# A change to a kernel

A Trainium2 kernel in raw Bass. Each change is traced through the code before it is run; then its result is given, and at the end why.

## The inputs

From the reference program:

~~~python
D_MODEL = 1024
BATCH = 1
SEQ = 512
DEPTH = 1
MEM_LEN = 256
NSA_HEADS = 8
NSA_HEAD_DIM = 64
NSA_KV_GROUPS = 2
NSA_HEADS_PER_GROUP = NSA_HEADS // NSA_KV_GROUPS
NSA_WIDTH = NSA_HEADS * NSA_HEAD_DIM
KV_WIDTH = NSA_KV_GROUPS * NSA_HEAD_DIM
NSA_GATE_WIDTH = NSA_HEADS * 3
CMP_BLOCK = 32
CMP_STRIDE = 16
CMP_HIDDEN = 256
SLC_BLOCK = 64
SLC_TOPN = 16
WINDOW = 512
Q_BLOCK = 128
FORCE_BONUS = 1e4
GMLP_WIDTH = 512
GMLP_GROUPS = 4
GMLP_GROUP_DIM = GMLP_WIDTH // GMLP_GROUPS
GMLP_CHUNK = 128
N_BRANCHES = 2
IN_SPLITS = (NSA_WIDTH, KV_WIDTH, KV_WIDTH, KV_WIDTH, KV_WIDTH, KV_WIDTH, KV_WIDTH,
             NSA_GATE_WIDTH, GMLP_WIDTH, GMLP_WIDTH, N_BRANCHES * D_MODEL)
IN_PROJ_WIDTH = NSA_WIDTH + 6 * KV_WIDTH + NSA_GATE_WIDTH + 2 * GMLP_WIDTH + N_BRANCHES * D_MODEL
XATTN_HEADS = 4
XATTN_HEAD_DIM = D_MODEL // XATTN_HEADS
PEER_HEADS = 8
PEER_KEYS = 128
PEER_EXPERTS = PEER_KEYS * PEER_KEYS
PEER_QUERY_DIM = 256
PEER_HALF = PEER_QUERY_DIM // 2
~~~

The reference program's inputs, by name, type and shape:

~~~text
x: float32 [1, 512, 1024]
mem: float32 [1, 256, 1024]
g_mix: float32 [1024]
w_in: float32 [1024, 4376]
cmp_pe_k: float32 [32, 64]
cmp_w1_k: float32 [2048, 256]
cmp_b1_k: float32 [256]
cmp_w2_k: float32 [256, 64]
cmp_pe_v: float32 [32, 64]
cmp_w1_v: float32 [2048, 256]
cmp_b1_v: float32 [256]
cmp_w2_v: float32 [256, 64]
gmlp_ln_g: float32 [512]
gmlp_ln_b: float32 [512]
gmlp_ws: float32 [4, 128, 128]
gmlp_bs: float32 [4, 128]
w_nsa_out: float32 [512, 1024]
w_gmlp_out: float32 [512, 1024]
w_mix_out: float32 [1024, 1024]
g_xattn: float32 [1024]
g_mem: float32 [1024]
w_xq: float32 [1024, 1024]
w_xkv: float32 [1024, 2048]
w_xo: float32 [1024, 1024]
g_peer: float32 [1024]
w_peer_q: float32 [1024, 2048]
peer_sub_keys: float32 [8, 2, 128, 128]
peer_u: float32 [16384, 1024]
peer_v: float32 [16384, 1024]
g_final: float32 [1024]
~~~

## The kernel

This version passes the check below. Parts that the changes do not touch are left out, as marked.

~~~python
import numpy as np
from contextlib import ExitStack
import concourse.bass as bass
from concourse import mybir
F32 = mybir.dt.float32
U32 = mybir.dt.uint32
ALU = mybir.AluOpType
ACT = mybir.ActivationFunctionType
AX = mybir.AxisListType
P = 128
S = 512
D = 1024
NT = S // P
KD = D // P
MEM = 256
NM = MEM // P
HEADS, DK, GROUPS = 8, 64, 2
BLOCK, STRIDE = 32, 16
NCMP = S // STRIDE - BLOCK // STRIDE + 1
HID = 256
GW = 512
XH, XD = 4, 256
PH, TOPK, KEYS = 8, 16, 128
EPS = 1e-6
NEG = -1e30
TINY = 1e-30
DK_SCALE = DK ** -0.5
XD_SCALE = XD ** -0.5
CHUNKS = [(0, 1), (1, NT - 1)]
N1 = NT - 1
PICKS0 = PH
GE = 4
NG = TOPK // GE
UG, VG = 4, 2
GE0 = 2
NG0 = TOPK // GE0
UG0, VG0 = 3, 2
ALL0 = PH * NG0
BESIDE_FROM, BESIDE_GROUPS = 2, 62
PROJECT_AT, SCORES_AT, TOPK_AT = 1, 3, 4
NSLOT = 4
def chunk_panels(ch):
    out = []
    for c in range(KD):
        if c % 4 == 0:
            out += [((ch, "nsa_out", c // 4), 0), ((ch, "gmlp_out", c // 4), 1)]
        out.append(((ch, "merge", c), 2 + c % 2))
    rest = [(ch, "mix", j) for j in range(4)] + [(ch, "xq", j) for j in range(4)] + [(ch, "xo", j) for j in range(4)]
    return out + [(p, i % NSLOT) for i, p in enumerate(rest)]
PRE = ([("q", j) for j in range(2)] + [("kvc", j) for j in range(2)] + [("kT",), ("vsw",)] +
       [("v", j) for j in range(2)] + [("w1k", j) for j in range(2)] + [("w1v", j) for j in range(2)] +
       [("u", j) for j in range(2)] + [("xkv", j) for j in range(8)])
PANELS = [(p, (i + 2) % NSLOT) for i, p in enumerate(PRE)] + chunk_panels(0) + chunk_panels(1)
def source_panel(name):
    if not isinstance(name[0], int):
        return PRE.index(name)
    _, key, j = name
    first = {"nsa_out": 0, "gmlp_out": 2, "merge": 4, "mix": 12, "xq": 16, "xo": 20}[key]
    return len(PRE) + first + j
def last_result(panel):
    if isinstance(panel[0], int):
        ch, key, j = panel
        n = CHUNKS[ch][1]
        return {"nsa_out": ("m1", ch, 4 * j + 3), "gmlp_out": ("m1", ch, 4 * j + 3), "merge": ("m1", ch, j),
                "mix": ("mix", ch, j // 2, n - 1), "xq": ("xqt", ch, 2 * j + 1), "xo": ("xo", ch, j // 2, n - 1)}[key]
    key, j = panel[0], panel[1] if len(panel) > 1 else 0
    return {"q": ("q", 2 * j + 1), "kvc": ("kvc", 2 * j + 1), "kT": ("kw",), "vsw": ("vsw", NT - 1),
            "v": ("v", NT - 1), "w1k": ("hid", 0), "w1v": ("hid", 1), "u": ("u", 2 * j + 1),
            "xkv": ("xk", 2 * j + 1) if j < 4 else ("xv", (j - 4) // 2, NM - 1)}[key]
def slot_turns():
    seen, last, out = [0] * NSLOT, [None] * NSLOT, {}
    for name, s in PANELS:
        out[name] = (s, seen[s], last[s])
        seen[s] += 1
        last[s] = name
    return out
NORMS = ([("mix", t) for t in range(NT)] + [("mem", t) for t in range(NM)] +
         [(k, t) for t0, n in CHUNKS for k in "xp" for t in range(t0, t0 + n)])
def items(ch):
    n = CHUNKS[ch][1]
    out = [("y", c) for c in range(KD)]
    out += [it for i in range(n) for it in (("mix", 0, i), ("mix", 1, i), ("nx", i))] + [("nx", n)]
    out += [("xq", c) for c in range(KD)] + [("xa", e) for e in range(XH * n + 3)]
    return out + [it for i in range(n) for it in (("xo", 0, i), ("xo", 1, i), ("np", i))] + [("np", n)]
def item_results(ch, item):
    k, i = item[0], item[1]
    t0, n = CHUNKS[ch]
    if k == "y":
        return [(r, ch, i) for r in ("a", "b", "m0", "m1")]
    if k in ("mix", "xo"):
        return [(k, ch, i, item[2])]
    if k in ("nx", "np"):
        if i == 0:
            return []
        m = NORMS.index((k[1], t0 + i - 1))
        return [("turn", m, 0), ("turn", m, 1)]
    if k == "xq":
        return [("xqt", ch, i)]
    out = [("xs", ch, i)] if i < XH * n else []
    if i >= 3 and (i - 3) % n == n - 1:
        out += [("xot", ch, (i - 3) // n, 0), ("xot", ch, (i - 3) // n, 1)]
    if 2 <= i < XH * n + 2:
        out.append(("xpt", ch, i - 2))
    return out
def interleaved():
    cost = {"y": 11, "mix": 7, "nx": 3, "xq": 5, "xa": 3, "xo": 7, "np": 5, "q1": 5, "s1": 4, "t1": 12}
    seq = items(1) + [("q1", 0), ("q1", 1), ("s1", 0), ("s1", 1)] + [("t1", i) for i in range(N1)]
    total, done, out = sum(cost[i[0]] for i in seq), 0, [[] for _ in range(ALL0)]
    for it in seq:
        out[BESIDE_FROM + done * (BESIDE_GROUPS - BESIDE_FROM) // total].append(it)
        done += cost[it[0]]
    return out
def psum_turns():
    names = []
    for m in range(NT):
        names += [("turn", m, 0), ("turn", m, 1)]
    names += [("q", c) for c in range(4)] + [("kvc", c) for c in range(4)] + [("ks",), ("kw",)]
    names += [("vsw", t) for t in range(NT)] + [("gates",)] + [("v", t) for t in range(NT)]
    names += [("hid", 0), ("hid", 1)] + [("u", c) for c in range(4)]
    names += [n for m in range(NT, NT + NM) for n in (("turn", m, 0), ("turn", m, 1))]
    names += [n for it in FIRST for n in step_results(it)]
    out, last, used = {}, [None] * 8, [0] * 8
    beside = [n for it in items(1) for n in item_results(1, it)]
    for group, banks in ((names, 8), (beside, 6)):
        for i, n in enumerate(group):
            b = i % banks
            out[n] = (b, used[b], last[b])
            used[b] += 1
            last[b] = n
        if banks == 8:
            last_before = list(last)
    return out, last_before, last
def units():
    return [(t, br, h) for t in range(NT) for br in (1, 2) for h in range(HEADS)]
PT_LAG, O_LAG = 2, 4
def step_results(it):
    k, i = it[0], it[1]
    if k == "item":
        return item_results(0, it[1:])
    if k == "cmp":
        return [("kcmp",), ("vcmp",)]
    if k == "c":
        out = [("cs", i, 0), ("cs", i, 1)] if i < NT else []
        out += [("co", i - 2)] if i >= 2 else []
        return out + ([("cpt", i - 1, 0), ("cpt", i - 1, 1)] if 1 <= i <= NT else [])
    if k == "att":
        nu = len(units())
        return ([("s", i)] if i < nu else []) + ([("o", i - O_LAG)] if i >= O_LAG else []) + \
               ([("pt", i - PT_LAG)] if PT_LAG <= i < nu + PT_LAG else [])
    return [it]
def spread(a, b, cost):
    def price(it):
        return cost[it[1] if it[0] == "item" else it[0]]
    out, total_a, total_b = [], sum(map(price, a)), sum(map(price, b))
    a, b, done_a, done_b = list(a), list(b), 0, 0
    while a or b:
        if not b or (a and done_a * total_b <= done_b * total_a):
            done_a += price(a[0])
            out.append(a.pop(0))
        else:
            done_b += price(b[0])
            out.append(b.pop(0))
    return out
def first_part():
    cost = {"spatial": 1, "c": 1, "xk": 1, "xv": 2, "att": 2, "ot": 2, "y": 2, "mix": 2, "nx": 5, "xq": 1, "xa": 2,
            "xo": 2, "np": 5}
    n0 = len(units()) // NT + O_LAG
    out = [("cmp", 0)]
    out += spread([("spatial", t) for t in range(NT)] + [("c", i) for i in range(NT + 2)],
                  [("xk", c) for c in range(KD)], cost)
    out += spread([("att", i) for i in range(n0)], [("xv", j, t) for j in range(2) for t in range(NM)], cost)
    out += spread([("att", i) for i in range(n0, len(units()) + O_LAG)],
                  [("ot", 0)] + [("item",) + it for it in items(0)], cost)
    return out + [("ot", t) for t in range(1, NT)]
FIRST = first_part()
def at_least(eng, sem, value):
    if not isinstance(value, int) or value > 0:
        eng.wait_ge(sem, value)
def stand(eng, sem, value):
    at_least(eng, sem, value)
    if not isinstance(value, int):
        eng.nop(nofuse=True)
class Chain:
    def __init__(self, eng, sem):
        self.eng, self.sem, self.base, self.n = eng, sem, 0, 0
    def step(self, ins):
        ins.then_inc(self.sem, 1)
        self.n += 1
    def join(self, but=0):
        stand(self.eng, self.sem, self.base + self.n - but)
    def link(self, ins):
        self.step(ins)
        self.join()
def hybrid_block(nc, x, mem, gains, w_panels, w_gates, cmp_pe, cmp_b1, cmp_w2, ln_gb, ws_t, bs, peer_w,
                 peer_u, peer_v, out):
    ctx = ExitStack()
    with ctx:
        BASE = 16640
        def at(name, shape, kb, dt=F32):
            return nc.alloc_sbuf_tensor_at(name, shape, dt, offset=BASE + int(kb * 1024))
        ctx.enter_context(nc.sbuf_tensor("arena", [P, 52992], F32))
        h = at("h", [P, NT, D], 0)
        hnT = at("hnT", [P, KD, S], 16)
        hnX = [at("hnX0", [P, KD, P], 172), at("hnX1", [P, KD, N1 * P], 16)]
        W = [at(f"W{s}", [P, 2048], 40 + 8 * s) for s in range(NSLOT)]
        small_at = [32.0]
        def small(name, shape, dt=F32):
            n = (int(np.prod(shape[1:])) * 4 + 31) // 32 * 32
            v = at(name, shape, small_at[0], dt)
            small_at[0] += n / 1024
            assert small_at[0] <= 40
            return v
        ident = small("ident", [P, P])
        wg = small("wg", [P, KD, 24])
        gates = small("gates", [P, NT, 24])
        pe_sb = small("pe_sb", [P, 2, BLOCK // 2])
        b1_sb = small("b1_sb", [P, 2, 2])
        w2_sb = small("w2_sb", [P, 2, 2, DK])
        hid_kb = small_at[0]
        hidT = small("hidT", [P, 2, 2, GROUPS * NCMP])
        kcT = small("kcT", [P, NCMP])
        vc = small("vc", [NCMP, GROUPS, DK])
        cmask = small("cmask", [P, NT, NCMP])
        ckeep = small("ckeep", [P, NT, NCMP])
        ssq = small("ssq", [P, 20])
        rms = small("rms", [P, 20])
        rinv = small("rinv", [P, 20])
        vsum = small("vsum", [P, 4, NT])
        cst = small("cst", [P, 4, HEADS])
        rmax = small("rmax", [P, 64])
        nmax = small("nmax", [P, 64])
        rsum = small("rsum", [P, 64])
        coef = small("coef", [P, 64])
        xst = small("xst", [P, 4, XH * NT])
        eps_col = small("eps_col", [P, 1])
        iota16 = small("iota16", [P, TOPK])
        qT = at("qT", [P, 4, S], 72)
        ksT = at("ksT", [P, S], 80)
        kwT = at("kwT", [P, S], 82)
        vsw = at("vsw", [P, NT, 2, P], 84)
        blk = at("blk", [P, 2, BLOCK // 2, GROUPS, NCMP], 88)
        vn = at("vn", [P, NT, GW], 96)
        oT = at("oT", [P, 4, S], 104)
        uT = at("uT", [P, 4, S], 112)
        sm = at("sm", [P, 3, S], 120)
        pr = at("pr", [P, 4, S], 126)
        pt = at("pt", [P, 3, S], 178)
        yT = [at("yT0", [P, KD, P], 160), at("yT1", [P, KD, N1 * P], 124)]
        otok = at("otok", [P, NT, GW], 136)
        causal = at("causal", [P, 7 * P], 184)
        ln_sb = at("ln_sb", [P, 2, GW], 203)
        wsT = at("wsT", [P, 4, P], 134)
        bs_sb = at("bs_sb", [P, 4, P], 188)
        gv = at("gv", [P, GW], 176)
        xn = at("xn", [P, 2, D], 96)
        sg = [at("sg0", [P, 2, P], 164), at("sg1", [P, 2, N1 * P], 180)]
        gb = [at(f"gain{n}", [P, D], kb) for n, kb in enumerate((168, 172, 199, 203, 199))]
        xkT = at("xkT", [P, KD, MEM], 88)
        xv = at("xv", [P, NM, D], 144)
        xqT = [at("xqT0", [P, KD, P], 152), at("xqT1", [P, KD, N1 * P], 104)]
        xoT = [at("xoT0", [P, KD, P], 160), at("xoT1", [P, KD, N1 * P], 124)]
        mnT = at("mnT", [P, KD, MEM], 152)
        mtok = at("mtok", [P, NM, D], 160)
        xpT = [at("xpT0", [P, NM, P], 165), at("xpT1", [P, NM, N1 * P], 176)]
        xp = at("xp", [P, 2, MEM], 100)
        xpn = at("xpn", [P, 2, MEM], 102)
        hp0 = at("hp0", [P, D], 168)
        hp1 = at("hp1", [P, N1, D], 104)
        pw = at("pw", [P, KD + 1, 2 * KEYS], 190)
        eidx = at("eidx", [P, N1 + 2, TOPK], hid_kb, U32)
        row_no = at("row_no", [P, N1 + 2, TOPK], hid_kb + 0.3125, U32)
        gate = at("gate", [P, N1 + 2, TOPK], hid_kb + 0.625)
        sc_rest = at("sc_rest", [P, 2, KEYS], 185)
        cand = at("cand", [P, TOPK, TOPK], 186)
        cand_rest = at("cand_rest", [P, TOPK * TOPK], 187)
        hot = at("hot", [P, 2, TOPK, TOPK], 187)
        hv = at("hv", [P, 2, TOPK], 189)
        hi = at("hi", [P, 2, TOPK], 189.125, U32)
        hif = at("hif", [P, 2, TOPK], 189.25)
        ij = at("ij", [P, 2, TOPK], 189.375, U32)
        ijf = at("ijf", [P, 2, TOPK], 189.5)
        sel = at("sel", [P, 2, TOPK], 189.625)
        best = at("best", [P, TOPK], 189.75)
        pos = at("pos", [P, TOPK], 189.8125, U32)
        ex = at("ex", [P, TOPK], 189.875)
        pst = at("pst", [P, 4], 189.9375)
        dot = at("dot", [P, TOPK], hid_kb - 1)
        gel = at("gel", [P, TOPK], hid_kb - 1 + 0.0625)
        wgt = at("wgt", [P, TOPK], hid_kb - 1 + 0.125)
        U0 = [at(f"U0_{g}", [P, GE0, D], kb) for g, kb in enumerate((72, 80, 136))]
        V0 = at("V0", [P, VG0, GE0, D], 152)
        pq0 = at("pq0", [P, 2, P], 179)
        U1 = at("U1", [P, UG * GE, D], 40)
        V1 = [at(f"V1_{g}", [P, GE, D], kb) for g, kb in enumerate((136, 120))]
        pq1 = at("pq1", [P, 2, N1 * P], 176)
        scs = at("scs", [P, N1, 2, KEYS], 180)
        diag1 = at("diag1", [P, 2, GE, P], 152)
        bank = ctx.enter_context(nc.psum_tensor("bank", [P, 8, 512], F32))
        PROJ0, SCORES0 = 6, 7
        PROJ1, SCORES1, OUT1 = 0, 1, 2
        def sem(name):
            return ctx.enter_context(nc.semaphore(name))
        panel_loaded = [sem(f"panel_loaded{s}") for s in range(NSLOT)]
        bank_filled = [sem(f"bank_filled{b}") for b in range(8)]
        x_loaded = [sem(f"x_loaded{t}") for t in range(NT)]
        gain_loaded = [sem(f"gain_loaded{n}") for n in range(5)]
        mem_loaded, small_loaded, consts_ready = sem("mem_loaded"), sem("small_loaded"), sem("consts_ready")
        rms_ready, normed, turned_act, turned_dve = sem("rms_ready"), sem("normed"), sem("turned_act"), sem("turned_dve")
        spatial_read, cs_read, co_read, s_read, a_read, b_read = (sem("spatial_read"), sem("cs_read"), sem("co_read"),
                                                                  sem("s_read"), sem("a_read"), sem("b_read"))
        q_ready, blk_ready, kt_ready, vsw_ready = sem("q_ready"), sem("blk_ready"), sem("kt_ready"), sem("vsw_ready")
        gates_ready, v_gelu, v_centred, v_std = sem("gates_ready"), sem("v_gelu"), sem("v_centred"), sem("v_std")
# ... lines 313 to 337 left out
        UNITS = units()
        BESIDE = interleaved()
        def panel(name, k, n):
            return W[slot_of[name][0]][:, :].rearrange("p (k n) -> p k n", k=k, n=n)
        def has_panel(eng, name):
            s, n, _ = slot_of[name]
            eng.wait_ge(panel_loaded[s], 16 * (n + 1))
        def need(eng, name):
            b, n, _ = bank_of[name]
            eng.wait_ge(bank_filled[b], n + 1)
            return bank[:, b, :]
        def nth(ch, j, i):
            return 2 * CHUNKS[0][1] * ch + 2 * i + j + 1
        def unit_no(ch, e):
            return XH * CHUNKS[0][1] * ch + e + 1
        def read_signal(name):
            key, i = name[0], name[1] if len(name) > 1 else 0
            j = name[2] if len(name) > 2 else 0
            if key in ("mix", "xo"):
                return {"mix": h1_ready, "xo": h2_ready}[key], nth(*name[1:])
            if key in ("a", "b", "m0", "m1", "xqt"):
                n = KD * i + j + 1
# ... lines 360 to 372 left out
        def free(ins, name):
            ins.then_inc(read_signal(name)[0], 1)
        def was_read(eng, name):
            eng.wait_ge(*read_signal(name))
        def norm_dst(m):
            kind, t = NORMS[m]
            if kind == "p":
                return hp0[:, :] if t == 0 else hp1[:, t - 1, :]
            return mtok[:, t, :] if kind == "mem" else xn[:, m % 2, :]
        def xn_free(eng, m):
            if NORMS[m][0] in ("mix", "x"):
                before = [b for b in range(m) if b % 2 == m % 2 and NORMS[b][0] in ("mix", "x")]
                if before:
                    need(eng, ("turn", before[-1], 1))
        def turned_dst(m, half):
            kind, t = NORMS[m]
            ks = slice(4 * half, 4 * half + 4)
            if kind == "mix":
                return hnT[:, ks, t * P:(t + 1) * P]
            if kind == "mem":
                return mnT[:, ks, t * P:(t + 1) * P]
            return hnX[0][:, ks, :] if t == 0 else hnX[1][:, ks, (t - 1) * P:t * P]
        def norm_no(kind, t):
            return NORMS.index((kind, t))
        def cols_of(ch):
            t0, n = CHUNKS[ch]
            return slice(t0 * P, (t0 + n) * P)
        def pick_no(hd, i):
            return PICKS0 + hd * N1 + i
        block = ctx.enter_context(nc.Block())
        @block.sync
        def _(sp):
            def gain(n):
                sp.dma_start(gb[n][:], gains[n, :].partition_broadcast(P)).then_inc(gain_loaded[n], 16)
# ... lines 407 to 429 left out
            gain(4)
            with sp.Fori(1, PH) as hd:
                sp.wait_ge(scores1_done, 2 * hd)
                sp.dma_start(pw[:], peer_w[bass.ds(hd, 1)].rearrange("o p k n -> (o p) k n")).then_inc(pw_loaded, 16)
# ... lines 434 to 438 left out
        def _(pool):
# ... lines 440 to 457 left out
            def gather(dst, table, slot, e, signal):
                pool.indirect_dma_start(dst, None, table, bass.IndirectOffsetOnAxis(
                    ap=row_no[:, slot, e:e + 1], axis=0)).then_inc(signal, 16)
            def take_picks(q, slot):
                stand(pool, picks_ready, q + 1)
                pool.tensor_copy(row_no[:, slot, :], eidx[:, slot, :]).then_inc(picks_taken, 1)
                stand(pool, picks_taken, q + 1)
            for G in range(ALL0 + 1):
                if G < ALL0 and G % NG0 == 0:
                    hd = G // NG0
                    at_least(pool, row0_added, (hd - 1) * TOPK)
                    take_picks(hd, N1 + hd % 2)
                for j in range(GE0):
                    if G < ALL0:
                        hd, k = divmod(G, NG0)
                        at_least(pool, dots0_done, GE0 * (G - UG0) + j + 1)
                        gather(U0[G % UG0][:, j, :], peer_u, N1 + hd % 2, k * GE0 + j, u0_loaded[G % UG0])
                    if G:
                        hd, k = divmod(G - 1, NG0)
                        at_least(pool, row0_added, GE0 * (G - 1 - VG0) + j + 1)
                        gather(V0[:, (G - 1) % VG0, j, :], peer_v, N1 + hd % 2, k * GE0 + j, v0_loaded[(G - 1) % VG0])
# ... lines 479 to 482 left out
                def rows_u(k):
                    stand(pool, dots1_done, b * NG + k - NG + 1)
                    for j in range(GE):
                        gather(U1[:, k * GE + j, :], peer_u, i, k * GE + j, u1_loaded[k])
                def rows_v(k):
                    stand(pool, v1_used, b * NG + k - VG + 1)
                    for j in range(GE):
                        gather(V1[k % VG][:, j, :], peer_v, i, k * GE + j, v1_loaded[k % VG])
# ... lines 491 to 501 left out
            for i in range(N1):
                batch(0, i)
            with pool.Fori(1, PH) as hd:
                for i in range(N1):
                    batch(hd, i)
        @block.tensor
        def _(pe):
            order = list(bank_of)
            def begin(name):
                assert order.pop(0) == name, name
                b, _, before = bank_of[name]
                if before:
                    was_read(pe, before)
                return bank[:, b, :]
            def filled(mm, name):
                mm.then_inc(bank_filled[bank_of[name][0]], 1)
            def all_turned(tiles):
                pe.wait_ge(turned_act, tiles)
                pe.wait_ge(turned_dve, tiles)
            def turn(m):
                pe.wait_ge(normed, m + 1)
                src = norm_dst(m)
                for half in range(2):
                    dst = begin(("turn", m, half))
                    for k in range(4):
                        kk = 4 * half + k
                        mm = pe.transpose(dst[:, k * P:(k + 1) * P], src[:, kk * P:(kk + 1) * P], ident[:])
                    filled(mm, ("turn", m, half))
            def product(name, w, act, k_tiles, width=512):
                dst = begin(name)[:, 0:width]
                for k in range(k_tiles):
                    mm = pe.matmul(dst, w(k), act(k), start=(k == 0), stop=(k == k_tiles - 1))
                filled(mm, name)
            def rows(name, act, first, j):
                dst = begin(name)
                for n in range(2):
                    pan = first[:-1] + (2 * j + n,)
                    has_panel(pe, pan)
                    w = panel(pan, KD, 256)
                    for k in range(KD):
                        mm = pe.matmul(dst[:, n * 256:(n + 1) * 256], act(k), w[:, k, :],
                                       start=(k == 0), stop=(k == KD - 1))
                filled(mm, name)
            def cols(key, first, c, act, width=512):
                pan = first[:-1] + (c // 2,)
                has_panel(pe, pan)
                w = panel(pan, KD, 256)
                product(key, lambda k: w[:, k, c % 2 * P:(c % 2 + 1) * P], act, KD, width)
            def hn(k):
                return hnT[:, k, :]
# ... lines 552 to 606 left out
            def spatial(t):
                pe.wait_ge(consts_ready, 7)
                pe.wait_ge(vn_ready, t + 1)
                dst = begin(("spatial", t))
                for g in range(4):
                    mm = pe.matmul(dst[:, g * P:(g + 1) * P], vn[:, t, g * P:(g + 1) * P], wsT[:, g, :],
                                   start=True, stop=True)
                filled(mm, ("spatial", t))
            def q_of(hd, t):
                g = hd // 4
                return qT[g * DK:(g + 1) * DK, hd % 4, t * P:(t + 1) * P]
# ... lines 618 to 673 left out
            def turn_output(t):
                pe.wait_ge(o_added, 16 * (t + 1))
                dst = begin(("ot", t))
                for k in range(4):
                    mm = pe.transpose(dst[:, k * P:(k + 1) * P], otok[:, t, k * P:(k + 1) * P], ident[:])
                filled(mm, ("ot", t))
            def item(ch, it):
# ... lines 681 to 683 left out
                if key == "y":
# ... lines 685 to 695 left out
                    for g in range(2):
                        product((f"m{g}", ch, i), lambda k: w[:, k, g * P:(g + 1) * P], lambda k: hnT[:, k, tok],
                                KD, n * P)
                elif key == "mix":
                    t = it[2]
                    pe.wait_ge(y_ready, KD * (ch + 1))
                    rows(("mix", ch, i, t), lambda k: yT[ch][:, k, t * P:(t + 1) * P], (ch, "mix", 0), i)
                elif key in ("nx", "np"):
                    if i:
                        turn(norm_no(key[1], t0 + i - 1))
                elif key == "xq":
                    all_turned(norm_no("x", t0 + n - 1) + 1)
                    cols(("xqt", ch, i), (ch, "xq", 0), i, lambda k: hnX[ch][:, k, :], n * P)
                elif key == "xa":
                    if i < XH * n:
                        hd, t = divmod(i, n)
# ... lines 712 to 725 left out
                    if 2 <= i < XH * n + 2:
# ... lines 727 to 730 left out
                        filled(mm, ("xpt", ch, i - 2))
                elif key == "xo":
                    t = it[2]
                    pe.wait_ge(xo_ready, KD * (ch + 1))
                    rows(("xo", ch, i, t), lambda k: xoT[ch][:, k, t * P:(t + 1) * P], (ch, "xo", 0), i)
            for it in FIRST:
                key, i = it[0], it[1]
# ... lines 738 to 748 left out
            def project0(hd):
                pe.wait_ge(pw_loaded, 16 * (hd + 1))
                at_least(pe, pq0_ready, hd)
                for p in range(2):
                    for k in range(KD):
                        mm = pe.matmul(bank[:, PROJ0, p * P:(p + 1) * P], pw[:, k, p * P:(p + 1) * P], hnX[0][:, k, :],
                                       start=(k == 0), stop=(k == KD - 1))
                mm.then_inc(proj0_done, 1)
            def scores0(hd):
                pe.wait_ge(pq0_ready, hd + 1)
                at_least(pe, gate_ready, hd)
                for p in range(2):
                    mm = pe.matmul(bank[:, SCORES0, p * KEYS:(p + 1) * KEYS], pq0[:, p, :], pw[:, KD, p * P:(p + 1) * P],
                                   start=True, stop=True)
                mm.then_inc(scores0_done, 1)
            def project1(hd, p):
                if p == 0:
                    pe.wait_ge(pw_loaded, 16 * (PH + hd + 1))
                at_least(pe, pq1_ready, 2 * hd + p)
                for k in range(KD):
                    mm = pe.matmul(bank[:, PROJ1, 0:N1 * P], pw[:, k, p * P:(p + 1) * P], hnX[1][:, k, :],
                                   start=(k == 0), stop=(k == KD - 1))
                mm.then_inc(proj1_done, 1)
            def scores1(hd, part):
                pe.wait_ge(pq1_ready, 2 * hd + 2)
                at_least(pe, sc_copied, 2 * hd + part)
                tiles = range(2) if part == 0 else range(2, N1)
                for t in tiles:
                    for p in range(2):
                        at_col = (t % 2 * 2 + p) * KEYS
                        mm = pe.matmul(bank[:, SCORES1, at_col:at_col + KEYS], pq1[:, p, t * P:(t + 1) * P],
                                       pw[:, KD, p * P:(p + 1) * P], start=True, stop=True)
                mm.then_inc(scores1_done, 1)
# ... lines 782 to 786 left out
            for G in range(ALL0):
                hd, k = divmod(G, NG0)
                if hd + 1 < PH and k == PROJECT_AT:
                    project0(hd + 1)
                if hd + 1 < PH and k == SCORES_AT:
                    scores0(hd + 1)
                for it in BESIDE[G]:
                    if it == ("q1", 0):
                        all_turned(len(NORMS))
                        for name in last_results:
                            was_read(pe, name)
                    if it[0] == "q1":
                        project1(0, it[1])
                    elif it[0] == "s1":
                        scores1(0, it[1])
                    elif it[0] != "t1":
                        item(1, it)
            pe.wait_ge(pq0_ready, PH)
            pe.wait_ge(gate_ready, PICKS0)
            def mix1(hd, i, k):
                b = hd * N1 + i
                pe.wait_ge(v1_loaded[k % VG], 16 * GE * (NG // VG * b + k // VG + 1))
                pe.wait_ge(diag1_ready, b * NG + k + 1)
                if k == 0:
                    at_least(pe, out1_added, b - N1 + 1)
                for j in range(GE):
                    for n in range(2):
                        mm = pe.matmul(bank[:, OUT1 + 2 * i + n, :], diag1[:, k % 2, j, :],
                                       V1[k % VG][:, j, n * 512:(n + 1) * 512],
                                       start=(k == 0 and j == 0), stop=(k == NG - 1 and j == GE - 1))
                mm.then_inc(v1_used, 1)
            def head(hd, more):
                for i in range(N1):
                    for k in range(NG):
                        mix1(hd, i, k)
                        if more and i == 0 and k in (0, 2):
                            project1(hd + 1, k // 2)
                        if more and i == 1 and k in (0, 2):
                            scores1(hd + 1, k // 2)
            head(0, True)
            with pe.Fori(1, PH - 1) as hd:
                head(hd, True)
            head(PH - 1, False)
        @block.scalar
        def _(act):
            link = Chain(act, act_chain)
            def rms_of(m, src, waste):
                link.link(act.activation(waste, src, ACT.Square, accum_out=ssq[:, m:m + 1]))
                act.activation(rms[:, m:m + 1], ssq[:, m:m + 1], ACT.Sqrt, bias=eps_col[:], scale=1.0 / D)\
                   .then_inc(rms_ready, 1)
            def copy_turned(m):
                src = need(act, ("turn", m, 0)).rearrange("p (k n) -> p k n", k=4)
                free(act.activation(turned_dst(m, 0), src, ACT.Copy), ("turn", m, 0))
# ... lines 840 to 874 left out
            def compressed(i):
                if i < NT:
                    act.wait_ge(cs_ready, i + 1)
                    act.activation(sm[:, i % 3, 0:HEADS * NCMP], sm[:, i % 3, 0:HEADS * NCMP], ACT.Exp,
                                   scale=DK_SCALE).then_inc(cexp_ready, 1)
                if 1 <= i <= NT:
                    if i >= 2:
                        need(act, ("co", i - 2))
                    for half in range(2):
                        src = need(act, ("cpt", i - 1, half))
                        free(act.activation(pt[0:NCMP, half, :], src[0:NCMP, :], ACT.Copy), ("cpt", i - 1, half))
# ... lines 886 to 900 left out
            def item(ch, it):
                key, i = it[0], it[1]
                t0, n = CHUNKS[ch]
                if key == "y":
                    at_least(act, y_ready, KD * ch + i)
                    for g in range(2):
                        src = need(act, (f"m{g}", ch, i))
                        free(act.activation(sg[ch][:, g, 0:n * P], src[:, 0:n * P], ACT.Sigmoid), (f"m{g}", ch, i))
                elif key in ("nx", "np"):
                    if i < n:
                        m = norm_no(key[1], t0 + i)
                        act.wait_ge(h1_ready if key == "nx" else h2_ready, nth(ch, 1, i))
                        xn_free(act, m)
                        rms_of(m, h[:, t0 + i, :], norm_dst(m))
                    if i:
                        copy_turned(norm_no(key[1], t0 + i - 1))
                elif key == "xq":
                    src = need(act, ("xqt", ch, i))
                    free(act.activation(xqT[ch][:, i, :], src[:, 0:n * P], ACT.Copy), ("xqt", ch, i))
                elif key == "xa":
                    if i < XH * n:
                        u = unit_no(ch, i)
# ... lines 923 to 948 left out
            def soft(q):
                act.wait_ge(soft_bias, q + 1)
                act.activation(ex[:], best[:], ACT.Exp, bias=pst[:, 0:1], accum_out=pst[:, 1:2])\
                   .then_inc(soft_exp, 1)
            def copy_query0(hd):
                act.wait_ge(proj0_done, hd + 1)
                act.activation(pq0[:].rearrange("p a n -> p (a n)"), bank[:, PROJ0, 0:2 * P], ACT.Copy)\
                   .then_inc(pq0_ready, 1)
            def next_head0(hd):
                act.wait_ge(scores0_done, hd + 1)
                act.dma_start(pw[:], peer_w[(hd + 1) % PH]).then_inc(pw_loaded, 16)
            def copy_query1(hd, p):
                act.wait_ge(proj1_done, 2 * hd + p + 1)
                act.activation(pq1[:, p, :], bank[:, PROJ1, 0:N1 * P], ACT.Copy).then_inc(pq1_ready, 1)
            def copy_scores1(hd, part):
                act.wait_ge(scores1_done, 2 * hd + part + 1)
                act.wait_ge(gate_ready, pick_no(hd, 0))
                tiles = slice(0, 2) if part == 0 else slice(2, N1)
                n = 2 * KEYS * (2 if part == 0 else N1 - 2)
                act.activation(scs[:, tiles, :, :].rearrange("p t a n -> p (t a n)"), bank[:, SCORES1, 0:n], ACT.Copy)\
                   .then_inc(sc_copied, 1)
            def diags(diag, slot, e0, count, signal):
                for j in range(count):
                    ins = act.activation(diag[:, slot, j, :], ident[:], ACT.Copy, scale=wgt[:, e0 + j:e0 + j + 1])
                ins.then_inc(signal, 1)
# ... lines 974 to 976 left out
            for G in range(ALL0):
                hd, k = divmod(G, NG0)
                e = k * GE0
                act.wait_ge(dots0_done, (G + 1) * GE0)
                act.activation(gel[:, e:e + GE0], dot[:, e:e + GE0], ACT.Gelu).then_inc(gelu0_done, 1)
                if hd + 1 < PH and k == PROJECT_AT:
                    copy_query0(hd + 1)
                if hd + 1 < PH and k == TOPK_AT:
                    next_head0(hd + 1)
                    soft(hd + 1)
                for it in BESIDE[G]:
                    if it[0] == "q1":
                        copy_query1(0, it[1])
                    elif it[0] == "s1":
                        copy_scores1(0, it[1])
                    elif it[0] == "t1":
                        soft(pick_no(0, it[1]))
                    else:
                        item(1, it)
            def gelus1(hd, i, k):
                act.wait_ge(dots1_done, (hd * N1 + i) * NG + k + 1)
                act.activation(gel[:, k * GE:(k + 1) * GE], dot[:, k * GE:(k + 1) * GE], ACT.Gelu)\
                   .then_inc(gelu1_done, 1)
            def diags1(hd, i, k):
                G = (hd * N1 + i) * NG + k
                act.wait_ge(w1_ready, G + 1)
                at_least(act, v1_used, G - 1)
                diags(diag1, k % 2, k * GE, GE, diag1_ready)
# ... lines 1005 to 1025 left out
            head(0, True)
            with act.Fori(1, PH - 1) as hd:
                head(hd, True)
            head(PH - 1, False)
            act.wait_ge(v1_used, PH * N1 * NG)
            for t in range(NT):
                if t:
                    act.wait_ge(out1_added, (PH - 1) * N1 + t)
                rms_of(len(NORMS) + t, h[:, t, :], V1[0][:, t, :])
        @block.vector
        def _(dve):
            link = Chain(dve, dve_chain)
            def normalise(m, src, gain, dst, signal):
                dve.wait_ge(rms_ready, m + 1)
                link.link(dve.reciprocal(rinv[:, m:m + 1], rms[:, m:m + 1]))
                dve.scalar_tensor_tensor(out=dst, in0=src, scalar=rinv[:, m:m + 1], in1=gain,
                                         op0=ALU.mult, op1=ALU.mult).then_inc(signal, 1)
            def norm(m):
                kind, t = NORMS[m]
                n = ("mix", "mem", "x", "p").index(kind)
                dve.wait_ge(gain_loaded[n], 16)
                xn_free(dve, m)
                normalise(m, (mtok if kind == "mem" else h)[:, t, :], gb[n][:], norm_dst(m), normed)
            def copy_turned(m):
                src = need(dve, ("turn", m, 1)).rearrange("p (k n) -> p k n", k=4)
                free(dve.tensor_copy(turned_dst(m, 1), src), ("turn", m, 1))
# ... lines 1052 to 1088 left out
            def compress():
                src = need(dve, ("kcmp",))
                free(dve.tensor_copy(kcT[:], src[:, 0:NCMP]), ("kcmp",))
                src = need(dve, ("vcmp",))
                free(dve.tensor_copy(vc[:].rearrange("p g n -> p (g n)"), src[0:NCMP, 0:GROUPS * DK]), ("vcmp",))
            def spatial(t):
                dve.wait_ge(u_ready, 4)
                src = need(dve, ("spatial", t))
                tmp = gv[:].rearrange("p (g n) -> p g n", g=4)
                at_least(dve, og_ready, t)
                free(dve.tensor_tensor(gv[:], src, bs_sb[:].rearrange("p g n -> p (g n)"), ALU.add), ("spatial", t))
                was_read(dve, ("spatial", t))
                cols = slice(t * P, (t + 1) * P)
                dve.tensor_tensor(uT[:, :, cols], tmp, uT[:, :, cols], ALU.mult).then_inc(og_ready, 1)
# ... lines 1103 to 1160 left out
            def item(ch, it):
# ... lines 1162 to 1164 left out
                if key == "y":
# ... lines 1166 to 1173 left out
                    dve.tensor_tensor(y, y, sg[ch][:, 1, 0:w], ALU.add).then_inc(y_ready, 1)
                elif key in ("mix", "xo"):
                    t = it[2]
                    src = need(dve, (key, ch, i, t))
                    part = h[:, t0 + t, i * 512:(i + 1) * 512]
                    free(dve.tensor_tensor(part, src, part, ALU.add), (key, ch, i, t))
                elif key in ("nx", "np"):
                    if i < n:
                        norm(norm_no(key[1], t0 + i))
                    if i:
                        copy_turned(norm_no(key[1], t0 + i - 1))
                elif key == "xa":
                    if i < XH * n:
                        u = unit_no(ch, i)
# ... lines 1188 to 1260 left out
            def topk0(hd):
                topk(hd, N1 + hd % 2, lambda p: bank[:, SCORES0, p * KEYS:(p + 1) * KEYS], scores0_done, hd + 1, hd - 1)
            def topk1(hd, i):
                topk(pick_no(hd, i), i, lambda p: scs[:, i, p, :], sc_copied, 2 * hd + (1 if i < 2 else 2),
                     pick_no(hd, i) - N1 + 1)
            def dots(u_rows, act_rows, e0, signal):
                for j in range(len(u_rows)):
                    ins = dve.tensor_tensor_reduce(out=u_rows[j], in0=u_rows[j], in1=act_rows, scale=1.0, scalar=0.0,
                                                   op0=ALU.mult, op1=ALU.add, accum_out=dot[:, e0 + j:e0 + j + 1])
                ins.then_inc(signal, 1)
            def weigh(slot, es, signal):
                dve.tensor_tensor(wgt[:, es], gel[:, es], gate[:, slot, es], ALU.mult).then_inc(signal, 1)
            def weigh0(G):
                dve.wait_ge(gelu0_done, G + 1)
                e = G % NG0 * GE0
                weigh(N1 + G // NG0 % 2, slice(e, e + GE0), w0_ready)
            def add_row0(G, j):
                if j == 0:
                    dve.wait_ge(v0_loaded[G % VG0], 16 * GE0 * (G // VG0 + 1))
                    dve.wait_ge(w0_ready, G + 1)
                e = G % NG0 * GE0 + j
                at_least(dve, row0_added, G * GE0 + j)
                dve.scalar_tensor_tensor(out=h[:, 0, :], in0=V0[:, G % VG0, j, :], scalar=wgt[:, e:e + 1],
                                         in1=h[:, 0, :], op0=ALU.mult, op1=ALU.add).then_inc(row0_added, 1)
            topk0(0)
            steps = peer.n
            for G in range(ALL0 + 1):
                hd, k = divmod(G, NG0)
                if G == 0:
                    dve.wait_ge(gate_ready, 1)
# ... lines 1291 to 1299 left out
                if G == ALL0:
                    break
                if hd + 1 < PH and k == TOPK_AT:
                    topk0(hd + 1)
                for it in BESIDE[G]:
                    if it[0] == "t1":
                        topk1(0, it[1])
                    elif it[0] not in ("q1", "s1"):
                        item(1, it)
            def add_out1(b, i):
                dve.wait_ge(v1_used, NG * (b + 1))
                src = bank[:, OUT1 + 2 * i:OUT1 + 2 * i + 2, :].rearrange("p n c -> p (n c)")
                dve.tensor_tensor(h[:, i + 1, :], src, h[:, i + 1, :], ALU.add).then_inc(out1_added, 1)
            def weigh1(hd, i, k):
                dve.wait_ge(gelu1_done, (hd * N1 + i) * NG + k + 1)
                weigh(i, slice(k * GE, (k + 1) * GE), w1_ready)
# ... lines 1316 to 1331 left out
            head(0, True)
            with dve.Fori(1, PH - 1) as hd:
                peer.base, peer.n = hd * (N1 * steps) + (PICKS0 + N1) * steps, 0
                head(hd, True)
            peer.base, peer.n = (PICKS0 + N1 * PH) * steps, 0
            head(PH - 1, False)
            add_out1(PH * N1 - 1, N1 - 1)
            dve.wait_ge(gain_loaded[4], 16)
            dve.wait_ge(dots1_done, PH * N1 * NG)
            for t in range(NT):
                normalise(len(NORMS) + t, h[:, t, :], gb[4][:], hp0[:] if t == 0 else hp1[:, t - 1, :], final_ready)
def _panels(w):
    k, n = w.shape
    wide = 2048 // (k // P)
    return np.ascontiguousarray(w.reshape(k // P, P, n // wide, wide).transpose(2, 1, 0, 3)).reshape(-1, P, 2048)
def kernel(**inputs):
    import concourse.bacc as bacc
    from concourse.bass_utils import run_bass_kernel_spmd
    a = {k: np.asarray(v) for k, v in inputs.items()}
    w_in = a["w_in"]
    q0, kc0, vc0, ks0, vs0, kw0, vw0, g0, u0, v0, m0 = [int(i) for i in np.cumsum(
        [0, 512, 128, 128, 128, 128, 128, 128, 24, 512, 512])]
    cols = []
# ... lines 1355 to 1364 left out
    win = _panels(w_in[:, cols])
    w1 = [np.ascontiguousarray(a[f"cmp_w1_{s}"].reshape(2, BLOCK // 4, P, HID).transpose(0, 2, 1, 3)).reshape(2, P, 2048)
          for s in "kv"]
    w_panels = np.concatenate([win[0:8], w1[0], w1[1], win[8:10], _panels(a["w_xkv"]), _panels(a["w_nsa_out"]),
                               _panels(a["w_gmlp_out"]), win[10:18], _panels(a["w_mix_out"]), _panels(a["w_xq"]),
                               _panels(a["w_xo"])])
    peer_w = a["w_peer_q"].reshape(KD, P, PH, 2 * KEYS).transpose(2, 1, 0, 3)
    keys = a["peer_sub_keys"].transpose(0, 3, 1, 2).reshape(PH, P, 1, 2 * KEYS)
    pe = [a[f"cmp_pe_{s}"].reshape(BLOCK // 2, 2, DK).transpose(1, 2, 0).reshape(P, BLOCK // 2) for s in "kv"]
    arrays = {
        "x": a["x"].reshape(S, D), "mem": a["mem"].reshape(MEM, D),
        "gains": np.stack([a[k] for k in ("g_mix", "g_mem", "g_xattn", "g_peer", "g_final")]),
        "w_panels": w_panels,
        "w_gates": w_in[:, g0:g0 + 24].reshape(KD, P, 24).transpose(1, 0, 2),
        "cmp_pe": np.stack(pe, axis=1),
        "cmp_b1": np.stack([a[f"cmp_b1_{s}"].reshape(2, P).T for s in "kv"], axis=1),
        "cmp_w2": np.stack([a[f"cmp_w2_{s}"].reshape(2, P, DK).transpose(1, 0, 2) for s in "kv"], axis=1),
        "ln_gb": np.stack([a["gmlp_ln_g"], a["gmlp_ln_b"]]),
        "ws_t": a["gmlp_ws"].transpose(2, 0, 1),
        "bs": a["gmlp_bs"],
        "peer_w": np.concatenate([peer_w, keys], axis=2),
        "peer_u": a["peer_u"], "peer_v": a["peer_v"],
    }
    nc = bacc.Bacc("TRN2", target_bir_lowering=False, num_devices=1)
    feed, args = {}, []
    for name, v in arrays.items():
        v = np.ascontiguousarray(v)
        feed[name + "_dram"] = v
        args.append(nc.dram_tensor(name + "_dram", v.shape, mybir.dt.from_np(v.dtype), kind="ExternalInput").ap())
    args.append(nc.dram_tensor("out_dram", (S, D), F32, kind="ExternalOutput").ap())
# ... lines 1395 to 1398 left out
~~~

## The check

Each version is built for the chip and then run in the instruction-level simulator with its race detector on. The run must end, and the outputs must be finite and agree with the reference within bounds. A version can fail by a data race, a semaphore race, a deadlock, NaN or inf, wrong values, a read of memory that it has not written, or a refusal by the build. The simulator fills memory that was never written with NaN and refuses most reads of bytes that still belong to an earlier tile. The race detector takes semaphore waits and drains, with what follows from them, as order. Queue order serves between TensorE's matmuls and transposes, except in the row-tile case below; on another engine it does not order a compute instruction's write after an earlier compute instruction's read, whatever the distance. It also counts as data races, when nothing orders them, two engines on one PSUM bank and 32-partition quadrant, reads included; two matmuls from different row tiles of one tiling mode into one bank and quadrant; and two Pool instructions in which different Q7 cores both read or both write the same 16 partitions, the cores being counted from each operand's start partition. A wait on an engine's compute instruction covers its earlier compute instructions. Most reads of SBUF or PSUM bytes last written under another tensor's name are refused, padding included.

## Change 1, to the kernel above

~~~diff
--- before.py
+++ after.py
@@ -103,7 +103,7 @@
         out.append(("xpt", ch, i - 2))
     return out
 def interleaved():
-    cost = {"y": 11, "mix": 7, "nx": 3, "xq": 5, "xa": 3, "xo": 7, "np": 5, "q1": 5, "s1": 4, "t1": 12}
+    cost = {"y": 12, "mix": 6, "nx": 1, "xq": 6, "xa": 2, "xo": 6, "np": 2, "q1": 2, "s1": 2, "t1": 16}
     seq = items(1) + [("q1", 0), ("q1", 1), ("s1", 0), ("s1", 1)] + [("t1", i) for i in range(N1)]
     total, done, out = sum(cost[i[0]] for i in seq), 0, [[] for _ in range(ALL0)]
     for it in seq:
~~~

### Trace

1. The diff has one hunk.
   - In `interleaved()` the `cost` table changes: y 11→12, mix 7→6, nx 3→1, xq 5→6, xa 3→2, xo 7→6, np 5→2, q1 5→2, s1 4→2, t1 12→16.
   - It touches no shape, bank or semaphore count. It only changes the index `G` of `BESIDE[G]` at which the tensor, scalar and vector queues emit each item.

2. Item counts for `items(1)`, n=3: y 8, mix 6, nx 4, xq 8, xa 4*3+3=15, xo 6, np 4. Then come q1 2, s1 2, t1 3.
   - Old total: 88+42+12+40+45+42+20 = 289, plus 10+8+36 = 343.
   - New total: 96+36+4+48+30+36+8 = 258, plus 4+4+48 = 314.

3. Slots follow `BESIDE_FROM + done * (BESIDE_GROUPS - BESIDE_FROM) // total`, that is 2 + done*60//total.
   - First item: done 0, G=2 in both versions.
   - Middle, first xq: new done 96+36+4=136, 8160//314=25, G=27. The old value was 142*60//343=24, G=26.
   - `("q1", 0)`: old 289*60=17340, //343=50, G=52. New 258*60=15480; 314*49=15386 and 314*50=15700, so 49 and G=51.
   - `("q1", 1)`: new 260*60=15600, //314=49, G=51.
   - s1: 15720//314=50 and 15840//314=50, both G=52.
   - t1: 15960//314=50, 16920//314=53, 17880//314=56, so G=52, 55, 58.
   - Last G is 58, below ALL0=64, so no list index overflows.

4. Does the order inside any queue's item list change? All three queues walk the same `BESIDE`, and `seq` is unchanged. The assertion in `begin` pops names in `seq` order, and banks 0 to 5 are assigned from `items(1)`, not from the costs. That suspicion closes: the items keep their mutual order, and only their place among the groups moves.

5. Does t1 still follow `topk0(7)`? Pick numbers are hd for row 0 and 8+i for t1. `topk0(7)` is at hd=6, k=TOPK_AT=4, G=52, and is emitted before the loop over `BESIDE[52]`. On the scalar queue `soft(7)` also precedes it. The first t1 at G=52 comes after both, so this order holds.

6. Does q1 still have its weights at G=51? G=51 is hd=6, k=3. The tensor queue first issues `scores0(7)` (k == SCORES_AT), then `project1(0, 0)`, which does `pe.wait_ge(pw_loaded, 16 * (PH + hd + 1))` = 144, nine loads.
   - `project0(hd)` waits for 16*(hd+1), so heads 0 to 7 account for eight loads, 128.
   - The ninth is `next_head0(7)`: `act.dma_start(pw[:], peer_w[(hd + 1) % PH])` loads head 0 again. Its only printed place is `hd + 1 < PH and k == TOPK_AT`, G=52.

7. Can the scalar queue reach G=52? At G=51 it waits for dots0_done and issues the gelu. k=3 is neither PROJECT_AT=1 nor TOPK_AT=4. It then meets q1 and runs `copy_query1(0, 0)`, whose first line is `act.wait_ge(proj1_done, 1)`.
   - proj1_done rises only at the end of `project1`, and the first one is held at pw_loaded 144.
   - The scalar queue therefore stands before `next_head0(7)`, and that load is what the tensor queue needs.

8. Could another queue supply the ninth load? The sync loop runs `sp.wait_ge(scores1_done, 2 * hd)` from hd=1 before loading `pw`. scores1_done needs `scores1(0, ...)`, which follows `project1` in the tensor queue. Part of the sync body is left out. However, the printed `project0` thresholds assign one load per head up to 128, and an earlier reload of `pw` would overwrite head 7 before `scores0(7)` reads it. The printed pattern leaves the ninth load with `next_head0(7)`.

9. Does the same cycle exist at the old G=52? There the scalar queue runs `next_head0(7)`, whose wait scores0_done 8 is met by the tensor queue at G=51, then `soft(7)`, then `copy_query1`. No cycle exists, so the boundary lies exactly between 51 and 52.

10. Could moving earlier items cause a race sooner? xqT1 (104 to 116), yT1 (124 to 136) and sg1 (180 to 183) do not meet V0 (152 to 168), U0 (72 to 88, 136 to 144), pq0 (179 to 180) or the pick scratch (185 to 190). Items use banks 0 to 5, while PROJ0 and SCORES0 are 6 and 7. xpT1 (176 to 179) also stays clear of pq0. Parts of `item` are left out, but its order is unchanged. No earlier fault appears.

11. The cycle is certain on every schedule: the tensor queue waits for pw_loaded 144, and the scalar queue waits for proj1_done 1 ahead of the DMA that would supply it. The vector queue then also starves, since its topk and weigh steps need scalar results. The forecast is a deadlock at group 51.

Verdict before the run: it deadlocks (chance of passing: 2 in 100).

### Result

The version deadlocked.

~~~text
DeadlockException: Deadlock detected!
simulate(): machine quiescent with 45 timeline(s) still parked — deadlock:
  core 0 I-10738: parked on SemWait { wait: SyncWait { sync_type: semaphore, id: 194, ant_name: Some("scores1_done"), wait_mode: sem_ge_reg, wait_value: None, wait_reg: Some("SP_tmp_318") }, receive_overhead_ns: 0 }
  core 0 I-1252: parked on SemWait { wait: SyncWait { sync_type: semaphore, id: 185, ant_name: Some("row0_added"), wait_mode: sem_ge_imm, wait_value: Some(105), wait_reg: None }, receive_overhead_ns: 8 }
  core 0 I-5284: parked on SemWait { wait: SyncWait { sync_type: semaphore, id: 168, ant_name: Some("pw_loaded"), wait_mode: sem_ge_imm, wait_value: Some(144), wait_reg: None }, receive_overhead_ns: 29 }
[cut]
~~~

## Trying a fix

Step 7 found it: `pw_loaded` 144 is `project1(0, 0)` at group 51, while `copy_query1(0, 0)` stands before `next_head0(7)` at 52. `scores1_done` is the sync loop's wait; `row0_added` 105 is the Pool gather at G=55. The tail needs a floor of 52.

~~~diff
--- before.py
+++ after.py
@@ -108,5 +108,8 @@
     total, done, out = sum(cost[i[0]] for i in seq), 0, [[] for _ in range(ALL0)]
     for it in seq:
-        out[BESIDE_FROM + done * (BESIDE_GROUPS - BESIDE_FROM) // total].append(it)
+        at = BESIDE_FROM + done * (BESIDE_GROUPS - BESIDE_FROM) // total
+        if it[0] in ("q1", "s1", "t1"):
+            at = max(at, (PH - 2) * NG0 + TOPK_AT)
+        out[at].append(it)
         done += cost[it[0]]
     return out
~~~

The floor is 6*8+4 = 52, so both q1 items follow `next_head0(7)` and all new costs stay. Both s1 items and the first t1 already stood at 52, and `seq` keeps its order. The new risk is that q1, s1 and a t1 share one group with `topk0(7)`; their waits chain forward through `gate_ready` 8 and `sc_copied` without a cycle. Left-out lines of `item` and `topk` remain a small risk. Chance of passing: 91 in 100.

The patched version passed the check.

The run confirms that holding the two q1 items at group 52 lets the program finish with every new cost kept; it was not run on a chip. The patch cures the fault and gives up only their proportional place at 51. For s1 and t1 the floor moves nothing here, so its use there is unproven. The costs are another place: t1 at 14 gives 15480//308 + 2 = 52 for the first q1 item, but that version was not run.

## Why change 1 failed

The deciding rule comes from the code: an in-order queue must issue a load before it waits for a result whose producer needs that load. Before the change, the old costs put the first q1 item in group 52, where `next_head0` precedes the `BESIDE` loop, and the second in group 53; nothing else guarded the order.

A chip would hang too: the Trainium skill's page on debugging hangs names unsatisfiable semaphore waits as a cause.

The trace in hindsight. Steps 6 and 7 decided it, using step 3's placement; they hold. The `proj1_done` wait is not in the shown part of the message and is read from the code. Step 8 inferred, with part of the sync body left out, that no other queue supplies the ninth load; the deadlock settles that doubt. Step 10's clearance of other races leaned partly on left-out parts of `item`. The failing run stopped too early to test all of it; the patched version ran to the end with the race detector on and passed.

To carry over. When a cost table places work among groups on several in-order queues, recompute the group of each item that needs a load issued at a fixed group. Check that the queue issuing the load does not first wait for that item's result.
